# A change to a kernel

A Trainium2 kernel in raw Bass. Each change is traced through the code before it is run; then its result is given, and at the end why.

## The inputs

From the reference program:

~~~python
D_MODEL = 2048
BATCH = 1
SEQ = 512
DEPTH = 1
HEAD_DIM = 64
N_HEADS_A = 16
N_HEADS_B = 16
N_KV_B = 2
REP_B = N_HEADS_B // N_KV_B
D_A = N_HEADS_A * HEAD_DIM
D_B = N_HEADS_B * HEAD_DIM
D_KV_B = N_KV_B * HEAD_DIM
D_MIX = D_A + D_B
IN_COLS = 3 * D_A + D_B + 2 * D_KV_B
N_ALIBI = N_HEADS_A + N_HEADS_B
DILATED_CFG = ((128, 1), (512, 4), (2048, 16))
SWA_WINDOW = 128
BLK = 128
D_FF = -(-(8 * D_MODEL) // (3 * 256)) * 256
EPS = 1e-6
kernel_name = "hybrid_dilated_swa_sink_alibi"
_drawn_inputs = setup_inputs
def setup_inputs(seed: int = 0) -> dict:
    key = jax.random.key(seed)
    ks = jax.random.split(key, 12)
    f32 = jnp.float32
    x = jax.random.normal(ks[0], (BATCH, SEQ, D_MODEL), f32)
    attn_norm = 1.0 + 0.05 * jax.random.normal(ks[1], (DEPTH, D_MODEL), f32)
    w_in = jax.random.normal(ks[2], (DEPTH, D_MODEL, IN_COLS), f32) * D_MODEL ** -0.5
    sinks = 0.5 * jax.random.normal(ks[3], (DEPTH, N_HEADS_B), f32)
    out_norm_a = 1.0 + 0.05 * jax.random.normal(ks[4], (DEPTH, D_A), f32)
    out_norm_b = 1.0 + 0.05 * jax.random.normal(ks[5], (DEPTH, D_B), f32)
    w_out = jax.random.normal(ks[6], (DEPTH, D_MIX, D_MODEL), f32) * D_MIX ** -0.5
    ffn_norm = 1.0 + 0.05 * jax.random.normal(ks[7], (DEPTH, D_MODEL), f32)
    w_gate = jax.random.normal(ks[8], (DEPTH, D_MODEL, D_FF), f32) * D_MODEL ** -0.5
    w_up = jax.random.normal(ks[9], (DEPTH, D_MODEL, D_FF), f32) * D_MODEL ** -0.5
    w_down = jax.random.normal(ks[10], (DEPTH, D_FF, D_MODEL), f32) * D_FF ** -0.5
    final_norm = 1.0 + 0.05 * jax.random.normal(ks[11], (D_MODEL,), f32)
    return {"x": x, "attn_norm": attn_norm, "w_in": w_in, "sinks": sinks,
            "out_norm_a": out_norm_a, "out_norm_b": out_norm_b, "w_out": w_out,
            "ffn_norm": ffn_norm, "w_gate": w_gate, "w_up": w_up, "w_down": w_down,
            "final_norm": final_norm}
def setup_inputs(seed=0):
    import zlib
    import numpy as np
    out = dict(_drawn_inputs(seed))
    spreads = {}
    factors = {}
    for name, (base, spread) in spreads.items():
        noise = np.random.default_rng([zlib.crc32(name.encode()), seed]).standard_normal(out[name].shape)
        drawn = base * np.exp(spread * noise) if base else spread * noise
        out[name] = __import__('jax').numpy.asarray(drawn.astype(out[name].dtype))
    for name, factor in factors.items():
        out[name] = (out[name] * factor).astype(out[name].dtype)
    return out
~~~

## The kernel

This version passes the check below. Parts that the changes do not touch are left out, as marked.

~~~python
import numpy as np
import concourse.bass as bass
from concourse import mybir
from concourse.alu_op_type import AluOpType as ALU
ACT = mybir.ActivationFunctionType
AX_X = mybir.AxisListType.X
F32 = mybir.dt.float32
F32R = mybir.dt.float32r
BYTES = 4
P = 128
SEQ = 512
D = 2048
DH = 64
HEADS = 16
D_A = HEADS * DH
D_KV = 2 * DH
IN_COLS = 3 * D_A + D_A + 2 * D_KV
FF = 5632
EPS = 1e-6
NT = SEQ // P
KD = D // P
NC = D // SEQ
PAIRS = HEADS // 2
RING = 4
AHEAD = RING - 1
UNIT = 512
WINDOW = 128
BIG = 1.0e30
FLOOR = 3.0e38
U_KVB = 0
U_PAIR = 8
U_OUT = U_PAIR + 16 * PAIRS
U_FFN = U_OUT + 64
STEPS_F = FF // SEQ
UNITS = U_FFN + 48 * STEPS_F
BANK_Q, BANK_K, BANK_V = 0, 1, 4
BANK_S = (2, 3)
BANK_PT, BANK_O = 5, 7
BANK_G = (0, 4, 6, 1)
BANK_X = (2, 3, 5, 7)
BANK_GATE, BANK_UP = (2, 5), (3, 7)
S_A = [(3, 2, 0, 0, 512, 768), (2, 3, 0, 0, 384, 384), (0, 3, 384, 0, 128, 0), (1, 2, 0, 0, 256, 128)]
S_B = [(0, 2, 0, 0, 128, 0), (1, 2, 128, 0, 256, 128), (2, 3, 0, 128, 256, 384), (3, 3, 256, 256, 256, 640)]
E_A = {b: (e, k0) for b, _, _, k0, _, e in S_A}
E_B = {b: (e, k0) for b, _, _, k0, _, e in S_B}
PT_A = [[(0, (0, 1, 2, 3), 0)], [(1, (1, 2, 3), 0), (3, (3,), 384)], [(2, (2, 3), 0)]]
PT_B = [[(0, (0, 1), 0), (1, (1, 2), 256)], [(2, (2, 3), 0), (3, (3,), 256)]]
ROUNDS = 10
HEAD = [("A", 0, 0), ("A", 1, 3), ("B", 0, 6), ("B", 1, 8)]
def build(nc, x, attn_norm, w_in, sinks, out_norm_a, out_norm_b, w_out, ffn_norm,
# ... lines 51 to 68 left out
    half = sb("half", [P, 8])
    tick = sb("tick", [P, 20])
    sums = sb("sums", [P, NT, NC])
    total = sb("total", [P, NT])
    mean = sb("mean", [P, 8])
    inv = sb("inv", [P, 8])
    raw = sb("raw", [P, RING, UNIT])
    w_hi = sb("w_hi", [P, RING, UNIT], F32R)
    w_lo = sb("w_lo", [P, RING, UNIT], F32R)
# ... lines 78 to 82 left out
    o_t = sb("o_t", [P, 2 * PAIRS, SEQ])
    place_g = spot[0]
    act_hi = sb("act_hi", [P, 4, SEQ], F32R)
    act_lo = sb("act_lo", [P, 4, SEQ], F32R)
    kb_all = sb("kb_all", [P, SEQ], at=place_g)
    vb_all = sb("vb_all", [P, NT, P], at=place_g + 2048)
    x_first = sb("x_first", [P, NT, D], at=place_o)
# ... lines 90 to 101 left out
    probs = [sb(f"probs{i}", [P, 10 * P]) for i in range(2)]
# ... lines 103 to 111 left out
    x_res = sb("x_res", [P, NT, D], at=place_x)
    y_a = sb("y_a", [P, NT, D], at=place_y)
    h2_lo = sb("h2_lo", [P, KD, SEQ], F32R, at=place_y)
    h2_hi = sb("h2_hi", [P, KD, SEQ], F32R, at=place_att)
    over = place_att + KD * SEQ * BYTES
    g_fin = sb("g_fin", [P, D], at=over)
    r2_bc = sb("r2_bc", [P, SEQ], at=over + 8192)
    r2_wide = sb("r2_wide", [P, NT, P], at=over + 10240)
    junk = sb("junk", [P, SEQ], at=over + 12288)
    gate_s = sb("gate_s", [P, SEQ], at=over + 14336)
    silu_s = sb("silu_s", [P, SEQ], at=over + 16384)
    up_s = sb("up_s", [P, SEQ], at=over + 18432)
    act_s = sb("act_s", [P, SEQ], at=over + 20480)
    bank = [nc.alloc_psum_tensor(f"bank{i}", [P, 512], F32) for i in range(8)]
    def sem(name):
        return nc.alloc_semaphore(name)
    raw_loaded = [sem(f"raw_loaded{i}") for i in range(RING)]
    w_hi_done, w_lo_done, w_used = sem("w_hi_done"), sem("w_lo_done"), sem("w_used")
    x_loaded = [sem(f"x_loaded{i}") for i in range(NC)]
    x_again = [sem(f"x_again{i}") for i in range(NC)]
    consts_loaded, ident_loaded, ones_done, gains_loaded = sem("consts_loaded"), sem("ident_loaded"), sem("ones_done"), sem("gains_loaded")
    xt_ready, xt_hi_done, xt_lo_done = sem("xt_ready"), sem("xt_hi_done"), sem("xt_lo_done")
    sq_done, total_done, mean_done, inv_done = sem("sq_done"), sem("total_done"), sem("mean_done"), sem("inv_done")
# ... lines 135 to 147 left out
    ssq_ready, act_hi_done, act_lo_done = sem("ssq_ready"), sem("act_hi_done"), sem("act_lo_done")
    grp_ready, grp_taken, y_done = sem("grp_ready"), sem("grp_taken"), sem("y_done")
    gu_ready, gu_taken, silu_done, act_done = sem("gu_ready"), sem("gu_taken"), sem("silu_done"), sem("act_done")
    neg_done, gfin_loaded = sem("neg_done"), sem("gfin_loaded")
    scaled, stored = sem("scaled"), sem("stored")
    w_in2, w_out2 = w_in[0], w_out[0]
    w_gate2, w_up2, w_down2 = w_gate[0], w_up[0], w_down[0]
    x2, out2 = x[0], out[0]
    gain_rows = probs[0]
    G_ATTN, G_FFN, G_OUT = 0, KD, 2 * KD
    block = nc.Block()
    block.__enter__()
    def col_in(kind, p):
        return {"q": 0, "k": D_A, "v": 2 * D_A, "qb": 3 * D_A}[kind] + p * P
    def ahead(v4, s):
        return (v4, AHEAD) if s == 0 else (v4 + 1, s - 1)
    def x_bank(k, base):
        return bank[(BANK_G if base and k >= KD - 4 else BANK_X)[k % 4]]
    def with_bank(blocks, i):
        return max(j for j, b in enumerate(blocks) if b[1] == blocks[i][1]) + 1
    def wait_group(eng, g, n, t, u4):
        if t < NT - 1:
            eng.wait_ge(grp_ready, 3 * (4 * g + n) + t + 1)
        else:
            eng.wait_ge(w_used, 4 * (u4 + n) + 4)
    @block.sync
    def _(sp):
        def load(u4, s, src, first=False):
            if not first:
                sp.wait_ge(w_lo_done, 4 * u4 - 3 + s)
            dst = raw[:, s, :]
            if len(src.shape) == 3:
                dst = dst.rearrange("p (k c) -> p k c", c=P)
            sp.dma_start(dst, src).then_inc(raw_loaded[s], 16)
        def tall(w, j, col):
            return w[512 * j:512 * (j + 1), bass.ds(col, P)].rearrange("(k p) c -> p k c", p=P)
        for j in range(4):
            load(0, j, tall(w_in2, j, 4 * D_A), first=True)
        for j in range(4):
            load(1, j, tall(w_in2, j, 4 * D_A + D_KV))
        with sp.Fori(0, PAIRS) as p:
            for c, kind in enumerate(("q", "k", "v", "qb")):
                for j in range(4):
                    load(U_PAIR // 4 + 4 * p + c, j, tall(w_in2, j, col_in(kind, p)))
        with sp.Fori(0, 4) as g:
            for n in range(NC):
                for k in range(4):
                    load(U_OUT // 4 + 4 * g + n, k, w_out2[bass.ds(g * 512 + P * k, P), 512 * n:512 * (n + 1)])
        with sp.Fori(0, STEPS_F) as i:
            for c in range(4):
                for h, w in enumerate((w_gate2, w_up2)):
                    for j in range(4):
                        load(U_FFN // 4 + 12 * i + 2 * c + h, j, tall(w, j, i * 512 + P * c))
            for n in range(NC):
                for k in range(4):
                    load(U_FFN // 4 + 12 * i + 8 + n, k,
                         w_down2[bass.ds(i * 512 + P * k, P), 512 * n:512 * (n + 1)])
        for t in range(NT):
            sp.wait_ge(scaled, t + 1)
            sp.dma_start(out2[P * t:P * (t + 1), :], x_res[:, t, :]).then_inc(stored, 16)
        sp.wait_ge(stored, 16 * NT)
    @block.tensor
    def _(pe):
        def three(out_ap, st_hi, st_lo, mv_hi, mv_lo, start, stop):
            nc.tensor.matmul(out_ap, st_hi, mv_hi, start=start, stop=False, skip_group_check=True)
            nc.tensor.matmul(out_ap, st_hi, mv_lo, start=False, stop=False, skip_group_check=True)
            return nc.tensor.matmul(out_ap, st_lo, mv_hi, start=False, stop=stop, skip_group_check=True)
        def turn_x(src, k, base):
            if base + k >= 4:
                pe.wait_ge(xt_lo_done, base + k - 3)
            b = x_bank(k, base)
            for t in range(NT):
                mm = nc.tensor.transpose(b[:, P * t:P * (t + 1)], src[:, t, P * k:P * (k + 1)], ident[:, :])
            mm.then_inc(xt_ready, 1)
# ... lines 222 to 226 left out
        def tall_unit(u4, j, b, hh, hl):
            pe.wait_ge(w_lo_done, 4 * u4 + j + 1)
            for k in range(4):
                ws = slice(P * k, P * (k + 1))
                mm = three(bank[b][:, :], w_hi[:, j, ws], w_lo[:, j, ws], hh[:, 4 * j + k, :], hl[:, 4 * j + k, :],
                           j == 0 and k == 0, j == 3 and k == 3)
            mm.then_inc(w_used, 1)
        def wide_unit(u4, s, g, split):
            n, k = s // 4, s % 4
            pe.wait_ge(w_lo_done, 4 * (u4 + n) + k + 1)
            if n == 0:
                pe.wait_ge(act_lo_done, split + k + 1)
            for t in range(NT):
                ts, b = slice(P * t, P * (t + 1)), bank[BANK_G[t]]
                if k == 0 and not (isinstance(g, int) and g == 0 and n == 0):
                    pe.wait_ge(grp_taken, 16 * g + 4 * n + t - 3)
                if k == 0 and isinstance(g, int) and g == 0 and n == 0:
                    pe.wait_ge(acc_taken, 2 + 4 * PAIRS if BANK_G[t] == BANK_K else 1 + 4 * PAIRS)
                nc.tensor.matmul(b[:, :], act_hi[:, k, ts], w_hi[:, k, :], start=k == 0, stop=False, skip_group_check=True)
                nc.tensor.matmul(b[:, :], act_hi[:, k, ts], w_lo[:, k, :], start=False, stop=False, skip_group_check=True)
                mm = nc.tensor.matmul(b[:, :], act_lo[:, k, ts], w_hi[:, k, :], start=False, stop=k == 3, skip_group_check=True)
                if k == 3 and t < NT - 1:
                    mm.then_inc(grp_ready, 1)
            mm.then_inc(w_used, 1)
# ... lines 251 to 354 left out
        def pair(p, a, kv):
            for c, b in enumerate((BANK_Q, BANK_K, BANK_V, BANK_K)):
                if c == 0:
                    pe.wait_ge(acc_taken, 1 if a is None else 4 * p - 1)
                if c in (1, 3):
                    pe.wait_ge(acc_taken, 4 * p + c + 1)
                if c == 2 and a is not None:
                    pe.wait_ge(acc_taken, 4 * p + 1)
                for j in range(4):
                    tall_unit(U_PAIR // 4 + 4 * p + c, j, b, h_hi, h_lo)
                    if a is not None:
                        attend(4 * c + j, a, kv)
                    if a is None and c == 0 and j == 1:
                        pe.wait_ge(acc_taken, 2)
                        turn_v().then_inc(vbt_ready, 1)
        pe.wait_ge(ident_loaded, 16)
        pe.wait_ge(gains_loaded, 16 * 4)
        rows = 2 * KD + 2 * PAIRS
        nc.tensor.transpose(bank[BANK_Q][:, 0:rows], gain_rows[0:rows, 0:P], ident[0:rows, 0:rows]).then_inc(gains_turned, 1)
        for k in range(8):
            if k % 4 == 0:
                pe.wait_ge(x_loaded[k // 4], 16)
            turn_x(x_first, k, 0)
        pe.wait_ge(gains_done, 1)
        for s in range(8):
            if s < 4:
                pe.wait_ge(xt_lo_done, 4 * s + 4)
            tall_unit(s // 4, s % 4, (BANK_Q, BANK_K)[s // 4], h_hi, h_lo)
            if s < 2:
                pe.wait_ge(x_loaded[2 + s], 16)
                for k in range(8 + 4 * s, 12 + 4 * s):
                    turn_x(x_first, k, 0)
            if s == 5:
                pe.wait_ge(xt_lo_done, KD)
                spread_r(squares[:, :].rearrange("p (t c) -> p t c", c=P), 1, BANK_PT)
# ... lines 390 to 396 left out
        for g in range(4):
            for s in range(16):
# ... lines 399 to 409 left out
                if g == 3 and s % 4 == 2 and s > 4:
                    n = s // 4 - 1
                    pe.wait_ge(grp_taken, 16 * g + 4 * n + 4)
                    for k in range(4 * n, 4 * n + 4):
                        turn_x(x_res, k, KD)
        def ffn(i, first):
            u = U_FFN // 4 + 12 * i
            for c in range(4):
                for h, banks in enumerate((BANK_GATE, BANK_UP)):
                    b = banks[c % 2]
                    if not first or c >= 2:
                        pe.wait_ge(gu_taken, 8 * i + 2 * c + h - 3)
                    elif b != BANK_X[3]:
                        pe.wait_ge(xt_lo_done, 2 * KD - 8 + BANK_X.index(b) + 1)
                    else:
                        pe.wait_ge(rbc_done, 2)
                    for j in range(4):
                        if first and c == 0 and h == 0:
                            pe.wait_ge(xt_lo_done, KD + 4 * j + 4)
                        tall_unit(u + 2 * c + h, j, b, h2_hi, h2_lo)
                        if first and c == 0 and h == 0 and j == 1:
                            pe.wait_ge(grp_taken, 64)
                            for k in range(12, KD):
                                turn_x(x_res, k, KD)
                        if first and c == 0 and h == 0 and j == 3:
                            pe.wait_ge(xt_lo_done, 2 * KD)
                            spread_r(r2_wide, 2, BANK_X[3])
            for s in range(16):
                wide_unit(u + 8, s, 4 + i, 16 + 4 * i)
        ffn(0, True)
        with pe.Fori(1, STEPS_F) as i:
            ffn(i, False)
    @block.scalar
    def _(act):
        def split(u4, s, wait_slot=True):
            act.wait_ge(raw_loaded[s], 16 * (u4 + 1))
            if wait_slot:
                act.wait_ge(w_used, 4 * u4 + s - 3)
            nc.scalar.activation(w_hi[:, s, :], raw[:, s, :], ACT.Copy).then_inc(w_hi_done, 1)
        def x_high(hi, k, base, g0):
            act.wait_ge(xt_ready, base + k + 1)
            nc.scalar.activation(hi[:, k, :], x_bank(k, base)[:, :], ACT.Copy,
                                 scale=gains[:, g0 + k:g0 + k + 1]).then_inc(xt_hi_done, 1)
        def x_square(src, n, out_ap, before):
            for t in range(NT):
                if before + 4 * n + t > 0:
                    act.wait_ge(sq_done, before + 4 * n + t)
                nc.scalar.activation(out_ap, src[:, t, 512 * n:512 * (n + 1)], ACT.Square,
                                     accum_out=sums[:, t, n:n + 1]).then_inc(sq_done, 1)
# ... lines 459 to 506 left out
        def attend(s, a):
            if s == 0 and not (isinstance(a, int) and a == 0):
                o_square(a - 1, 1)
            if s == 1:
                exps(a, 0, S_A[:3], 0)
            if s == 2:
                exps(a, 0, S_A[3:], 3)
            if s == 3:
                act.wait_ge(vt_ready, a + 1)
                if isinstance(a, int) and a == 0:
                    act.wait_ge(zero_done, 4)
                nc.scalar.activation(v_hi["A"][:, :, 0:4:3, :], bank[BANK_O][:, :].rearrange("p (t h d) -> p t h d", h=2, d=DH),
                                     ACT.Copy).then_inc(va_hi_done, 1)
            if s == 4:
                exps(a, 1, S_A[:3], 0)
            if s == 5:
                exps(a, 1, S_A[3:], 3)
                pt_high(a, 0, 0)
            if s == 6:
                pt_high(a, 0, 1)
            if s == 7:
                pt_high(a, 0, 2)
                exps(a, 2, S_B, 0)
            if s in (9, 10, 11):
                pt_high(a, 1, s - 9)
            if s == 11:
                exps(a, 3, S_B, 0)
            if s == 12:
                o_square(a, 0)
                pt_high(a, 2, 0)
            if s == 13:
                pt_high(a, 2, 1)
            if s in (14, 15):
                pt_high(a, 3, s - 14)
        def pair(p, a):
            for s in range(16):
                split(*ahead(U_PAIR // 4 + 4 * p + s // 4, s % 4))
                if a is not None:
                    attend(s, a)
                if s == 1 and a is not None:
                    high(q_hi["B"][:, :], proj[1][:, :], acc_taken, 4 * p + 2, qb_hi_done)
                if s == 5:
                    if a is not None:
                        act.wait_ge(s_ready, 16 * a + 8)
                    high(q_hi["A"][:, :], proj[0][:, :], acc_taken, 4 * p + 3, qa_hi_done)
                if s == 8:
                    high(k_hi["A"][:, :], proj[1][:, :], acc_taken, 4 * p + 4, ka_hi_done)
                if s == 2 and a is None:
                    kv_high(0)
        act.dma_start(ident[:, :], c_ident).then_inc(ident_loaded, 16)
        for g, (src, r0, n) in enumerate(((attn_norm, 0, KD), (ffn_norm, KD, KD), (out_norm_a, 2 * KD, PAIRS),
                                          (out_norm_b, 2 * KD + PAIRS, PAIRS))):
            act.dma_start(gain_rows[r0:r0 + n, 0:P], src[0, :].rearrange("(k p) -> k p", p=P)).then_inc(gains_loaded, 16)
        for n in range(NC):
            act.dma_start(x_first[:, :, 512 * n:512 * (n + 1)],
                          x2[:, 512 * n:512 * (n + 1)].rearrange("(t p) c -> p t c", p=P)).then_inc(x_loaded[n], 16)
        for dst, src in ((dist, c_dist), (lnm, c_lnm), (band, c_band), (slope, c_slope), (sink, sinks[0, :].partition_broadcast(P))):
            act.dma_start(dst[:, :], src).then_inc(consts_loaded, 16)
        for u in range(4):
            split(0, u, wait_slot=False)
        act.wait_ge(gains_done, 1)
        for n in range(NC):
            for k in range(4 * n, 4 * n + 4):
                x_high(h_hi, k, 0, G_ATTN)
            if n >= 2:
                split(1, n - 2)
            act.wait_ge(x_loaded[n], 16)
            x_square(x_first, n, probs[1][:, 0:512], 0)
        for s in range(3, 8):
            split(*ahead(s // 4, s % 4))
        act.wait_ge(consts_loaded, 16 * 5)
        pair(0, None)
        pair(1, 0)
        with act.Fori(2, 5) as p:
# ... lines 581 to 591 left out
        for g in range(4):
            for s in range(16):
# ... lines 594 to 612 left out
                if g == 3 and s > 4 and s % 4 == 3:
                    for k in range(s - 7, s - 3):
                        x_high(h2_hi, k, KD, G_FFN)
        act.wait_ge(grp_taken, 64)
        x_square(x_res, 3, junk[:, :], 16)
        act.dma_start(g_fin[:, :], final_norm.partition_broadcast(P)).then_inc(gfin_loaded, 16)
        def ffn(i, first, last):
            for s in range(48):
                if not last or s < 48 - AHEAD:
                    split(*ahead(U_FFN // 4 + 12 * i + s // 4, s % 4))
                if first and s == 2:
                    for k in range(12, KD):
                        x_high(h2_hi, k, KD, G_FFN)
                if s < 32 and s % 8 == 5:
                    c = s // 8
                    act.wait_ge(gu_taken, 8 * i + 2 * c + 1)
                    if not (first and c == 0):
                        act.wait_ge(act_done, 4 * i + c)
                    nc.scalar.activation(silu_s[:, :], gate_s[:, :], ACT.Silu).then_inc(silu_done, 1)
                if s in (8, 16, 24, 32):
                    c = s // 8 - 1
                    act.wait_ge(act_done, 4 * i + c + 1)
                    nc.scalar.activation(act_hi[:, c, :], act_s[:, :], ACT.Copy).then_inc(act_hi_done, 1)
                if last and s >= 36 and s % 4 == 0:
                    n = (s - 36) // 4
                    act.wait_ge(grp_taken, 64 + 16 * (STEPS_F - 1) + 4 * n + 4)
                    x_square(x_res, n, junk[:, :], 32)
        ffn(0, True, False)
        with act.Fori(1, STEPS_F - 1) as i:
            ffn(i, False, False)
        ffn(STEPS_F - 1, False, True)
        act.wait_ge(grp_taken, 64 + 16 * STEPS_F)
        x_square(x_res, 3, junk[:, :], 32)
    @block.vector
    def _(dve):
        def split(u4, s):
            dve.wait_ge(w_hi_done, 4 * u4 + s + 1)
            nc.vector.tensor_tensor(w_lo[:, s, :], raw[:, s, :], w_hi[:, s, :].bitcast(F32), ALU.subtract).then_inc(w_lo_done, 1)
        def x_low(hi, lo, k, base, g0):
            dve.wait_ge(xt_hi_done, base + k + 1)
            nc.vector.scalar_tensor_tensor(lo[:, k, :], x_bank(k, base)[:, :], gains[:, g0 + k:g0 + k + 1],
                                           hi[:, k, :].bitcast(F32), ALU.mult, ALU.subtract).then_inc(xt_lo_done, 1)
        def low_half(dst, src, hi, q, count, done):
            dve.wait_ge(q, count)
            nc.vector.tensor_tensor(dst, src, hi.bitcast(F32), ALU.subtract).then_inc(done, 1)
# ... lines 658 to 717 left out
        def attend(s, a):
            if s == 0:
                if not (isinstance(a, int) and a == 0):
                    take_o(a - 1, 1)
                set_bias(a, 0)
            if s == 1:
                lows(a, 0, S_A[:3], 0)
            if s == 2:
                lows(a, 0, S_A[3:], 3)
            if s == 3:
                denominators(a, 0)
                low_half(v_lo["A"][:, :, 0:4:3, :], bank[BANK_O][:, :].rearrange("p (t h d) -> p t h d", h=2, d=DH),
                         v_hi["A"][:, :, 0:4:3, :], va_hi_done, a + 1, va_lo_done)
                set_bias(a, 1)
            if s == 4:
                lows(a, 1, S_A[:3], 0)
            if s == 5:
                lows(a, 1, S_A[3:], 3)
                pt_low(a, 0, 0)
            if s == 6:
                denominators(a, 1)
                pt_low(a, 0, 1)
                set_bias(a, 2)
            if s == 7:
                pt_low(a, 0, 2)
                lows(a, 2, S_B, 0)
            if s == 8:
                denominators(a, 2)
            if s in (9, 10, 11):
                pt_low(a, 1, s - 9)
            if s == 9:
                set_bias(a, 3)
            if s == 10:
                lows(a, 3, S_B, 0)
            if s == 12:
                denominators(a, 3)
                take_o(a, 0)
                pt_low(a, 2, 0)
            if s == 13:
                pt_low(a, 2, 1)
            if s in (14, 15):
                pt_low(a, 3, s - 14)
        def pair(p, a):
            u = U_PAIR + 16 * p
            for s in range(16):
                split(*ahead(U_PAIR // 4 + 4 * p + s // 4, s % 4))
                if s == 0 and a is not None:
                    dve.wait_ge(ka_lo_done, p)
                    take(proj[1][:, :], BANK_K, -0.125, u)
                if s == 0 and a is None:
                    take(proj[0][:, :], BANK_K, 1.0, u)
                if a is not None:
                    attend(s, a)
                if s == 1 and a is not None:
                    low_half(q_lo["B"][:, :], proj[1][:, :], q_hi["B"][:, :], qb_hi_done, p, qb_lo_done)
                if s == 2 and a is None:
                    kv_low(0)
                if s == 4:
                    if a is None:
                        dve.wait_ge(vbt_ready, 1)
                    else:
                        dve.wait_ge(vt_ready, p)
                    take(proj[0][:, :], BANK_Q, -0.125, u + 4)
                if s == 6:
                    low_half(q_lo["A"][:, :], proj[0][:, :], q_hi["A"][:, :], qa_hi_done, p + 1, qa_lo_done)
                if s == 8:
                    take(proj[1][:, :], BANK_K, 1.0, u + 8)
                    low_half(k_lo["A"][:, :], proj[1][:, :], k_hi["A"][:, :], ka_hi_done, p + 1, ka_lo_done)
                if s == 12:
                    take(proj[0][:, :], BANK_V, 1.0, u + 12)
        dve.wait_ge(gains_turned, 1)
        rows = 2 * KD + 2 * PAIRS
        nc.vector.tensor_copy(gains[:, :], bank[BANK_Q][:, 0:rows]).then_inc(gains_done, 1)
        for u in range(4):
            split(0, u)
        dve.wait_ge(gains_done, 1)
        for n in range(NC):
            for k in range(4 * n, 4 * n + 4):
                x_low(h_hi, h_lo, k, 0, G_ATTN)
            if n >= 2:
                split(1, n - 2)
        split(1, 2)
        dve.wait_ge(ones_done, 2)
# ... lines 801 to 821 left out
        def add_group(g, n, u4):
            cols = slice(512 * n, 512 * (n + 1))
            for t in range(NT):
                wait_group(dve, g, n, t, u4)
                b = bank[BANK_G[t]][:, :]
                xt, yt = x_res[:, t, cols], y_a[:, t, cols]
                if isinstance(g, int) and g == 0:
                    nc.vector.tensor_copy(yt, b).then_inc(grp_taken, 1)
                elif isinstance(g, int) and g == 1:
                    nc.vector.tensor_tensor(yt, b, yt, ALU.add).then_inc(grp_taken, 1)
                    if n == 0 and t == 0:
                        dve.wait_ge(inv_done, 2)
# ... lines 834 to 867 left out
                if g == 3 and s > 4 and s % 4 == 3:
                    for k in range(s - 7, s - 3):
                        x_low(h2_hi, h2_lo, k, KD, G_FFN)
        def ffn(i, first, last):
            u = U_FFN + 48 * i
            for s in range(48):
                if not last or s < 48 - AHEAD:
                    split(*ahead(U_FFN // 4 + 12 * i + s // 4, s % 4))
                if first and s == 2:
                    for k in range(12, KD):
                        x_low(h2_hi, h2_lo, k, KD, G_FFN)
                    row_means(2, 0)
                    widen_r(r2_wide, 2, 3)
                if first and s == 4:
                    dve.wait_ge(rbc_ready, 2)
                    nc.vector.tensor_copy(r2_bc[:, :], bank[BANK_X[3]][:, :]).then_inc(rbc_done, 1)
                    dve.wait_ge(rbc_done, 2)
                if s < 32 and s % 8 == 4:
                    c = s // 8
                    dve.wait_ge(w_used, u + s)
                    if not (first and c == 0):
                        dve.wait_ge(silu_done, 4 * i + c)
                    nc.vector.tensor_tensor(gate_s[:, :], bank[BANK_GATE[c % 2]][:, :], r2_bc[:, :], ALU.mult).then_inc(gu_taken, 1)
                if s in (8, 16, 24, 32):
                    c = s // 8 - 1
                    dve.wait_ge(w_used, u + s)
                    nc.vector.tensor_tensor(up_s[:, :], bank[BANK_UP[c % 2]][:, :], r2_bc[:, :], ALU.mult).then_inc(gu_taken, 1)
                    dve.wait_ge(gu_taken, 8 * i + 2 * c + 2)
                    dve.wait_ge(silu_done, 4 * i + c + 1)
                    if not (first and c == 0):
                        dve.wait_ge(act_lo_done, 16 + 4 * i + c)
                    nc.vector.tensor_tensor(act_s[:, :], up_s[:, :], silu_s[:, :], ALU.mult).then_inc(act_done, 1)
                if s in (9, 17, 25, 33):
                    c = s // 8 - 1
                    low_half(act_lo[:, c, :], act_s[:, :], act_hi[:, c, :], act_hi_done, 16 + 4 * i + c + 1, act_lo_done)
                if s >= 32 and s % 4 == 3:
                    add_group(4 + i, (s - 32) // 4, u // 4 + 8)
        ffn(0, True, False)
        with dve.Fori(1, STEPS_F - 1) as i:
            ffn(i, False, False)
        ffn(STEPS_F - 1, False, True)
        row_means(3, 0)
        dve.wait_ge(inv_done, 4)
        dve.wait_ge(gfin_loaded, 16)
        for t in range(NT):
            nc.vector.scalar_tensor_tensor(x_res[:, t, :], x_res[:, t, :], inv[:, t:t + 1], g_fin[:, :],
                                           ALU.mult, ALU.mult).then_inc(scaled, 1)
    @block.gpsimd
    def _(pool):
        def invert(count, n):
            pool.wait_ge(mean_done, count)
            nc.gpsimd.tensor_tensor(inv[:, 0:n], mean[:, 0:n], half[:, 0:n], ALU.pow).then_inc(inv_done, 1)
        def scale_rows(a, h):
            pool.wait_ge(inv_den_done, 4 * a + h + 1)
            nc.gpsimd.tensor_tensor(tick[:, 16 + h:17 + h], half[:, 0:1], half[:, 0:1], ALU.add)
            for b, _, _, _, keys, e in (S_A if HEAD[h][0] == "A" else S_B):
                row = probs[h % 2][:, e:e + keys]
                nc.gpsimd.tensor_scalar(row, row, inv_den[:, 4 * h + b:4 * h + b + 1], 1.0, ALU.mult, ALU.mult).then_inc(p_ready, 1)
        def add_squares(a, j):
            s = sq_sum["AB"[j]][:, :]
            pool.wait_ge(o_sq_done, 2 * a + j + 1)
            nc.gpsimd.tensor_tensor(s, s, squares[:, :], ALU.add).then_inc(sq_added, 1)
        def attend(a):
            if not (isinstance(a, int) and a == 0):
                add_squares(a - 1, 1)
            scale_rows(a, 0)
            scale_rows(a, 1)
            scale_rows(a, 2)
            scale_rows(a, 3)
            add_squares(a, 0)
        nc.gpsimd.memset(ones[:, :], 1.0).then_inc(ones_done, 1)
        nc.gpsimd.memset(half[:, :], -0.5).then_inc(ones_done, 1)
        for kind in "AB":
            for v in (v_hi, v_lo):
                nc.gpsimd.memset(v[kind][:, :, 1:3, :].bitcast(F32), 0.0).then_inc(zero_done, 1)
        for kind in "AB":
            nc.gpsimd.memset(sq_sum[kind][:, :], 0.0).then_inc(zero_done, 1)
        pool.wait_ge(ones_done, 2)
        pool.wait_ge(zero_done, 6)
        invert(1, NT)
        attend(0)
        with pool.Fori(1, PAIRS) as a:
            attend(a)
        add_squares(PAIRS - 1, 1)
        invert(2, 8)
        invert(3, NT)
        invert(4, NT)
    block.__exit__(None, None, None)
def constants():
    i = np.arange(P)[:, None]
# ... lines 958 to 965 left out
    slope = np.tile(np.concatenate([s[0::2], s[1::2]])[None, :], (P, 1)).astype(np.float32)
    return {"c_dist": dist, "c_lnm": lnm, "c_band": band, "c_slope": np.ascontiguousarray(slope),
            "c_ident": np.eye(P, dtype=np.float32)}
INPUTS = ["x", "attn_norm", "w_in", "sinks", "out_norm_a", "out_norm_b", "w_out", "ffn_norm",
          "w_gate", "w_up", "w_down", "final_norm"]
def kernel(**inputs):
# ... lines 972 to 977 left out
    for name, a in given.items():
        arrays[f"in_{name}"] = a
        args[name] = nc.dram_tensor(f"in_{name}", a.shape, mybir.dt.from_np(a.dtype), kind="ExternalInput").ap()
    args["out"] = nc.dram_tensor("out_x", (1, SEQ, D), F32, kind="ExternalOutput").ap()
# ... lines 982 to 985 left out
~~~

## The check

Each version is built for the chip and then run in the instruction-level simulator with its race detector on. The run must end, and the outputs must be finite and agree with the reference within bounds. A version can fail by a data race, a semaphore race, a deadlock, NaN or inf, wrong values, a read of memory that it has not written, or a refusal by the build. The simulator fills memory that was never written with NaN and refuses most reads of bytes that still belong to an earlier tile.

## Change 1, to the kernel above

~~~diff
--- before.py
+++ after.py
@@ -39,6 +39,8 @@
 BANK_G = (0, 4, 6, 1)
 BANK_X = (2, 3, 5, 7)
 BANK_GATE, BANK_UP = (2, 5), (3, 7)
+LAST = [(t, n) for n in range(NC) for t in (0, 1)] + [(t, n) for t in (2, 3) for n in range(NC)]
+LAST_BANK = (0, 4, 6, 1, 2, 3, 5, 7)
 S_A = [(3, 2, 0, 0, 512, 768), (2, 3, 0, 0, 384, 384), (0, 3, 384, 0, 128, 0), (1, 2, 0, 0, 256, 128)]
 S_B = [(0, 2, 0, 0, 128, 0), (1, 2, 128, 0, 256, 128), (2, 3, 0, 128, 256, 384), (3, 3, 256, 256, 256, 640)]
 E_A = {b: (e, k0) for b, _, _, k0, _, e in S_A}
@@ -127,7 +129,7 @@
         return nc.alloc_semaphore(name)
     raw_loaded = [sem(f"raw_loaded{i}") for i in range(RING)]
     w_hi_done, w_lo_done, w_used = sem("w_hi_done"), sem("w_lo_done"), sem("w_used")
-    x_loaded = [sem(f"x_loaded{i}") for i in range(NC)]
+    x_loaded = [sem(f"x_loaded{i}") for i in range(2 * NC)]
     x_again = [sem(f"x_again{i}") for i in range(NC)]
     consts_loaded, ident_loaded, ones_done, gains_loaded = sem("consts_loaded"), sem("ident_loaded"), sem("ones_done"), sem("gains_loaded")
     xt_ready, xt_hi_done, xt_lo_done = sem("xt_ready"), sem("xt_hi_done"), sem("xt_lo_done")
@@ -150,6 +152,7 @@
     gu_ready, gu_taken, silu_done, act_done = sem("gu_ready"), sem("gu_taken"), sem("silu_done"), sem("act_done")
     neg_done, gfin_loaded = sem("neg_done"), sem("gfin_loaded")
     scaled, stored = sem("scaled"), sem("stored")
+    last_ready, gained, scaled_act = sem("last_ready"), sem("gained"), sem("scaled_act")
     w_in2, w_out2 = w_in[0], w_out[0]
     w_gate2, w_up2, w_down2 = w_gate[0], w_up[0], w_down[0]
     x2, out2 = x[0], out[0]
@@ -163,6 +166,12 @@
         return (v4, AHEAD) if s == 0 else (v4 + 1, s - 1)
     def x_bank(k, base):
         return bank[(BANK_G if base and k >= KD - 4 else BANK_X)[k % 4]]
+    def group_bank(n, t, ffn):
+        return bank[(BANK_X if ffn and n % 2 else BANK_G)[t]]
+    def last_weights(n, k):
+        if n == 0:
+            return w_hi[:, k, :], w_lo[:, k, :]
+        return h2_hi[:, 4 * n + k, :], h2_lo[:, 4 * n + k, :]
     def with_bank(blocks, i):
         return max(j for j, b in enumerate(blocks) if b[1] == blocks[i][1]) + 1
     def wait_group(eng, g, n, t, u4):
@@ -181,8 +190,11 @@
             sp.dma_start(dst, src).then_inc(raw_loaded[s], 16)
         def tall(w, j, col):
             return w[512 * j:512 * (j + 1), bass.ds(col, P)].rearrange("(k p) c -> p k c", p=P)
-        for j in range(4):
-            load(0, j, tall(w_in2, j, 4 * D_A), first=True)
+        for n in range(2 * NC):
+            cols = slice(256 * n, 256 * (n + 1))
+            sp.dma_start(x_first[:, :, cols], x2[:, cols].rearrange("(t p) c -> p t c", p=P)).then_inc(x_loaded[n], 16)
+            if n % 2:
+                load(0, n // 2, tall(w_in2, n // 2, 4 * D_A), first=True)
         for j in range(4):
             load(1, j, tall(w_in2, j, 4 * D_A + D_KV))
         with sp.Fori(0, PAIRS) as p:
@@ -202,10 +214,12 @@
                 for k in range(4):
                     load(U_FFN // 4 + 12 * i + 8 + n, k,
                          w_down2[bass.ds(i * 512 + P * k, P), 512 * n:512 * (n + 1)])
-        for t in range(NT):
+        for t in range(NT - 1):
             sp.wait_ge(scaled, t + 1)
             sp.dma_start(out2[P * t:P * (t + 1), :], x_res[:, t, :]).then_inc(stored, 16)
-        sp.wait_ge(stored, 16 * NT)
+        sp.wait_ge(scaled, NT)
+        sp.dma_start(out2[P * (NT - 1):SEQ, 0:D // 2], x_res[:, NT - 1, 0:D // 2]).then_inc(stored, 16)
+        sp.wait_ge(stored, 16 * (NT + 1))
     @block.tensor
     def _(pe):
         def three(out_ap, st_hi, st_lo, mv_hi, mv_lo, start, stop):
@@ -231,14 +245,19 @@
                 mm = three(bank[b][:, :], w_hi[:, j, ws], w_lo[:, j, ws], hh[:, 4 * j + k, :], hl[:, 4 * j + k, :],
                            j == 0 and k == 0, j == 3 and k == 3)
             mm.then_inc(w_used, 1)
-        def wide_unit(u4, s, g, split):
+        def wide_unit(u4, s, g, split, ffn=False):
             n, k = s // 4, s % 4
             pe.wait_ge(w_lo_done, 4 * (u4 + n) + k + 1)
             if n == 0:
                 pe.wait_ge(act_lo_done, split + k + 1)
             for t in range(NT):
-                ts, b = slice(P * t, P * (t + 1)), bank[BANK_G[t]]
-                if k == 0 and not (isinstance(g, int) and g == 0 and n == 0):
+                ts, b = slice(P * t, P * (t + 1)), group_bank(n, t, ffn)
+                if k == 0 and ffn:
+                    if n == 1 and t == 0:
+                        pe.wait_ge(gu_taken, 8 * (g - 3))
+                    if n != 1:
+                        pe.wait_ge(grp_taken, 16 * g + 4 * n + t - 7)
+                elif k == 0 and not (isinstance(g, int) and g == 0 and n == 0):
                     pe.wait_ge(grp_taken, 16 * g + 4 * n + t - 3)
                 if k == 0 and isinstance(g, int) and g == 0 and n == 0:
                     pe.wait_ge(acc_taken, 2 + 4 * PAIRS if BANK_G[t] == BANK_K else 1 + 4 * PAIRS)
@@ -372,8 +391,8 @@
         rows = 2 * KD + 2 * PAIRS
         nc.tensor.transpose(bank[BANK_Q][:, 0:rows], gain_rows[0:rows, 0:P], ident[0:rows, 0:rows]).then_inc(gains_turned, 1)
         for k in range(8):
-            if k % 4 == 0:
-                pe.wait_ge(x_loaded[k // 4], 16)
+            if k % 2 == 0:
+                pe.wait_ge(x_loaded[k // 2], 16)
             turn_x(x_first, k, 0)
         pe.wait_ge(gains_done, 1)
         for s in range(8):
@@ -381,8 +400,9 @@
                 pe.wait_ge(xt_lo_done, 4 * s + 4)
             tall_unit(s // 4, s % 4, (BANK_Q, BANK_K)[s // 4], h_hi, h_lo)
             if s < 2:
-                pe.wait_ge(x_loaded[2 + s], 16)
                 for k in range(8 + 4 * s, 12 + 4 * s):
+                    if k % 2 == 0:
+                        pe.wait_ge(x_loaded[k // 2], 16)
                     turn_x(x_first, k, 0)
             if s == 5:
                 pe.wait_ge(xt_lo_done, KD)
@@ -412,13 +432,15 @@
                     pe.wait_ge(grp_taken, 16 * g + 4 * n + 4)
                     for k in range(4 * n, 4 * n + 4):
                         turn_x(x_res, k, KD)
-        def ffn(i, first):
+        def ffn(i, first, last=False):
             u = U_FFN // 4 + 12 * i
             for c in range(4):
                 for h, banks in enumerate((BANK_GATE, BANK_UP)):
                     b = banks[c % 2]
-                    if not first or c >= 2:
+                    if c >= 2:
                         pe.wait_ge(gu_taken, 8 * i + 2 * c + h - 3)
+                    elif not first:
+                        pe.wait_ge(grp_taken, 16 * (4 + i) - 3 + BANK_X.index(b))
                     elif b != BANK_X[3]:
                         pe.wait_ge(xt_lo_done, 2 * KD - 8 + BANK_X.index(b) + 1)
                     else:
@@ -434,11 +456,36 @@
                         if first and c == 0 and h == 0 and j == 3:
                             pe.wait_ge(xt_lo_done, 2 * KD)
                             spread_r(r2_wide, 2, BANK_X[3])
-            for s in range(16):
-                wide_unit(u + 8, s, 4 + i, 16 + 4 * i)
+            if not last:
+                for s in range(16):
+                    wide_unit(u + 8, s, 4 + i, 16 + 4 * i, ffn=True)
+        def last_products(g, u):
+            for m, (t, n) in enumerate(LAST):
+                if m % 2 and m < 8:
+                    continue
+                todo = [(m, t), (m + 1, t + 1)] if m < 8 else [(m, t)]
+                for k in range(4):
+                    if m < 8:
+                        pe.wait_ge(w_lo_done, 4 * (u + 8 + n) + k + 1)
+                    if m == 0:
+                        pe.wait_ge(act_lo_done, 4 * g + k + 1)
+                    for mi, ti in todo:
+                        if k == 0 and mi < 8:
+                            pe.wait_ge(grp_taken, 16 * g - 7 + BANK_G.index(LAST_BANK[mi]) if mi < 4 else 16 * g)
+                            if mi == 4:
+                                pe.wait_ge(gu_taken, 8 * STEPS_F)
+                        elif k == 0:
+                            pe.wait_ge(grp_taken, 16 * g + mi - 7)
+                        b, ts = bank[LAST_BANK[mi % 8]], slice(P * ti, P * (ti + 1))
+                        wh, wl = last_weights(n, k)
+                        mm = three(b[:, :], act_hi[:, k, ts], act_lo[:, k, ts], wh, wl, k == 0, k == 3)
+                        if k == 3:
+                            mm.then_inc(last_ready, 1)
         ffn(0, True)
-        with pe.Fori(1, STEPS_F) as i:
+        with pe.Fori(1, STEPS_F - 1) as i:
             ffn(i, False)
+        ffn(STEPS_F - 1, False, last=True)
+        last_products(3 + STEPS_F, U_FFN // 4 + 12 * (STEPS_F - 1))
     @block.scalar
     def _(act):
         def split(u4, s, wait_slot=True):
@@ -557,23 +604,25 @@
         for g, (src, r0, n) in enumerate(((attn_norm, 0, KD), (ffn_norm, KD, KD), (out_norm_a, 2 * KD, PAIRS),
                                           (out_norm_b, 2 * KD + PAIRS, PAIRS))):
             act.dma_start(gain_rows[r0:r0 + n, 0:P], src[0, :].rearrange("(k p) -> k p", p=P)).then_inc(gains_loaded, 16)
-        for n in range(NC):
-            act.dma_start(x_first[:, :, 512 * n:512 * (n + 1)],
-                          x2[:, 512 * n:512 * (n + 1)].rearrange("(t p) c -> p t c", p=P)).then_inc(x_loaded[n], 16)
         for dst, src in ((dist, c_dist), (lnm, c_lnm), (band, c_band), (slope, c_slope), (sink, sinks[0, :].partition_broadcast(P))):
             act.dma_start(dst[:, :], src).then_inc(consts_loaded, 16)
-        for u in range(4):
-            split(0, u, wait_slot=False)
         act.wait_ge(gains_done, 1)
         for n in range(NC):
             for k in range(4 * n, 4 * n + 4):
                 x_high(h_hi, k, 0, G_ATTN)
-            if n >= 2:
+            if n < 2:
+                split(0, 2 * n, wait_slot=False)
+                split(0, 2 * n + 1, wait_slot=False)
+            else:
                 split(1, n - 2)
-            act.wait_ge(x_loaded[n], 16)
-            x_square(x_first, n, probs[1][:, 0:512], 0)
+            act.wait_ge(x_loaded[2 * n], 16)
+            act.wait_ge(x_loaded[2 * n + 1], 16)
+            if n > 0:
+                x_square(x_first, n - 1, probs[1][:, 0:512], 0)
         for s in range(3, 8):
             split(*ahead(s // 4, s % 4))
+            if s == 3:
+                x_square(x_first, 3, probs[1][:, 0:512], 0)
         act.wait_ge(consts_loaded, 16 * 5)
         pair(0, None)
         pair(1, 0)
@@ -616,10 +665,16 @@
         act.wait_ge(grp_taken, 64)
         x_square(x_res, 3, junk[:, :], 16)
         act.dma_start(g_fin[:, :], final_norm.partition_broadcast(P)).then_inc(gfin_loaded, 16)
+        def squares_of(m0, count):
+            for m in range(m0, m0 + count):
+                t, n = LAST[m]
+                act.wait_ge(grp_taken, 16 * (3 + STEPS_F) + m + 1)
+                act.wait_ge(sq_done, 32 + m)
+                nc.scalar.activation(junk[:, :], x_res[:, t, 512 * n:512 * (n + 1)], ACT.Square,
+                                     accum_out=sums[:, t, n:n + 1]).then_inc(sq_done, 1)
         def ffn(i, first, last):
-            for s in range(48):
-                if not last or s < 48 - AHEAD:
-                    split(*ahead(U_FFN // 4 + 12 * i + s // 4, s % 4))
+            for s in range(32 if last else 48):
+                split(*ahead(U_FFN // 4 + 12 * i + s // 4, s % 4))
                 if first and s == 2:
                     for k in range(12, KD):
                         x_high(h2_hi, k, KD, G_FFN)
@@ -633,16 +688,29 @@
                     c = s // 8 - 1
                     act.wait_ge(act_done, 4 * i + c + 1)
                     nc.scalar.activation(act_hi[:, c, :], act_s[:, :], ACT.Copy).then_inc(act_hi_done, 1)
-                if last and s >= 36 and s % 4 == 0:
-                    n = (s - 36) // 4
-                    act.wait_ge(grp_taken, 64 + 16 * (STEPS_F - 1) + 4 * n + 4)
-                    x_square(x_res, n, junk[:, :], 32)
         ffn(0, True, False)
         with act.Fori(1, STEPS_F - 1) as i:
             ffn(i, False, False)
         ffn(STEPS_F - 1, False, True)
-        act.wait_ge(grp_taken, 64 + 16 * STEPS_F)
-        x_square(x_res, 3, junk[:, :], 32)
+        u4 = U_FFN // 4 + 12 * STEPS_F - 4
+        split(u4, AHEAD)
+        act.wait_ge(act_done, 4 * STEPS_F)
+        nc.scalar.activation(act_hi[:, 3, :], act_s[:, :], ACT.Copy).then_inc(act_hi_done, 1)
+        act.wait_ge(w_used, 4 * u4)
+        done = 0
+        for j in range(4, 16):
+            act.wait_ge(raw_loaded[j % 4], 16 * (u4 + j // 4 + 1))
+            nc.scalar.activation(h2_hi[:, j, :], raw[:, j % 4, :], ACT.Copy).then_inc(w_hi_done, 1)
+            if j in (9, 13):
+                squares_of(done, 2)
+                done += 2
+        squares_of(done, 16 - done)
+        act.wait_ge(inv_done, 7)
+        act.wait_ge(gained, NC)
+        nc.scalar.activation(x_res[:, NT - 1, D // 2:D], o_t[:, 2:4, :].rearrange("p a c -> p (a c)"), ACT.Copy,
+                             scale=inv[:, NT - 1:NT]).then_inc(scaled_act, 1)
+        act.wait_ge(scaled_act, 1)
+        act.dma_start(out2[P * (NT - 1):SEQ, D // 2:D], x_res[:, NT - 1, D // 2:D]).then_inc(stored, 16)
     @block.vector
     def _(dve):
         def split(u4, s):
@@ -788,13 +856,14 @@
         dve.wait_ge(gains_turned, 1)
         rows = 2 * KD + 2 * PAIRS
         nc.vector.tensor_copy(gains[:, :], bank[BANK_Q][:, 0:rows]).then_inc(gains_done, 1)
-        for u in range(4):
-            split(0, u)
         dve.wait_ge(gains_done, 1)
         for n in range(NC):
             for k in range(4 * n, 4 * n + 4):
                 x_low(h_hi, h_lo, k, 0, G_ATTN)
-            if n >= 2:
+            if n < 2:
+                split(0, 2 * n)
+                split(0, 2 * n + 1)
+            else:
                 split(1, n - 2)
         split(1, 2)
         dve.wait_ge(ones_done, 2)
@@ -823,7 +892,7 @@
             cols = slice(512 * n, 512 * (n + 1))
             for t in range(NT):
                 wait_group(dve, g, n, t, u4)
-                b = bank[BANK_G[t]][:, :]
+                b = group_bank(n, t, not isinstance(g, int) or g >= 4)[:, :]
                 xt, yt = x_res[:, t, cols], y_a[:, t, cols]
                 if isinstance(g, int) and g == 0:
                     nc.vector.tensor_copy(yt, b).then_inc(grp_taken, 1)
@@ -868,11 +937,20 @@
                 if g == 3 and s > 4 and s % 4 == 3:
                     for k in range(s - 7, s - 3):
                         x_low(h2_hi, h2_lo, k, KD, G_FFN)
+        def take_up(i, c, first):
+            dve.wait_ge(w_used, U_FFN + 48 * i + 8 * (c + 1))
+            nc.vector.tensor_tensor(up_s[:, :], bank[BANK_UP[c % 2]][:, :], r2_bc[:, :], ALU.mult).then_inc(gu_taken, 1)
+            dve.wait_ge(gu_taken, 8 * i + 2 * c + 2)
+            dve.wait_ge(silu_done, 4 * i + c + 1)
+            if not (first and c == 0):
+                dve.wait_ge(act_lo_done, 16 + 4 * i + c)
+            nc.vector.tensor_tensor(act_s[:, :], up_s[:, :], silu_s[:, :], ALU.mult).then_inc(act_done, 1)
+        def act_low_ffn(i, c):
+            low_half(act_lo[:, c, :], act_s[:, :], act_hi[:, c, :], act_hi_done, 16 + 4 * i + c + 1, act_lo_done)
         def ffn(i, first, last):
             u = U_FFN + 48 * i
-            for s in range(48):
-                if not last or s < 48 - AHEAD:
-                    split(*ahead(U_FFN // 4 + 12 * i + s // 4, s % 4))
+            for s in range(32 if last else 48):
+                split(*ahead(U_FFN // 4 + 12 * i + s // 4, s % 4))
                 if first and s == 2:
                     for k in range(12, KD):
                         x_low(h2_hi, h2_lo, k, KD, G_FFN)
@@ -889,34 +967,70 @@
                         dve.wait_ge(silu_done, 4 * i + c)
                     nc.vector.tensor_tensor(gate_s[:, :], bank[BANK_GATE[c % 2]][:, :], r2_bc[:, :], ALU.mult).then_inc(gu_taken, 1)
                 if s in (8, 16, 24, 32):
-                    c = s // 8 - 1
-                    dve.wait_ge(w_used, u + s)
-                    nc.vector.tensor_tensor(up_s[:, :], bank[BANK_UP[c % 2]][:, :], r2_bc[:, :], ALU.mult).then_inc(gu_taken, 1)
-                    dve.wait_ge(gu_taken, 8 * i + 2 * c + 2)
-                    dve.wait_ge(silu_done, 4 * i + c + 1)
-                    if not (first and c == 0):
-                        dve.wait_ge(act_lo_done, 16 + 4 * i + c)
-                    nc.vector.tensor_tensor(act_s[:, :], up_s[:, :], silu_s[:, :], ALU.mult).then_inc(act_done, 1)
+                    take_up(i, s // 8 - 1, first)
                 if s in (9, 17, 25, 33):
-                    c = s // 8 - 1
-                    low_half(act_lo[:, c, :], act_s[:, :], act_hi[:, c, :], act_hi_done, 16 + 4 * i + c + 1, act_lo_done)
+                    act_low_ffn(i, s // 8 - 1)
                 if s >= 32 and s % 4 == 3:
                     add_group(4 + i, (s - 32) // 4, u // 4 + 8)
         ffn(0, True, False)
         with dve.Fori(1, STEPS_F - 1) as i:
             ffn(i, False, False)
         ffn(STEPS_F - 1, False, True)
-        row_means(3, 0)
-        dve.wait_ge(inv_done, 4)
+        last, u4 = STEPS_F - 1, U_FFN // 4 + 12 * STEPS_F - 4
+        split(u4, AHEAD)
+        take_up(last, 3, False)
+        act_low_ffn(last, 3)
         dve.wait_ge(gfin_loaded, 16)
-        for t in range(NT):
+        def add_last(m):
+            t, n = LAST[m]
+            cols = slice(512 * n, 512 * (n + 1))
+            dve.wait_ge(last_ready, m + 1)
+            nc.vector.tensor_tensor(x_res[:, t, cols], bank[LAST_BANK[m % 8]][:, :], x_res[:, t, cols], ALU.add).then_inc(grp_taken, 1)
+            if t == NT - 1:
+                dve.wait_ge(grp_taken, 16 * (3 + STEPS_F) + m + 1)
+                nc.vector.tensor_tensor(o_t[:, n, :], x_res[:, t, cols], g_fin[:, cols], ALU.mult).then_inc(gained, 1)
+        def finish_mean(t, squares_done):
+            dve.wait_ge(sq_done, 32 + squares_done)
+            nc.vector.tensor_reduce(total[:, t:t + 1], sums[:, t, :], AX_X, ALU.add).then_inc(total_done, 1)
+            dve.wait_ge(total_done, 3 + t)
+            nc.vector.tensor_scalar(mean[:, t:t + 1], total[:, t:t + 1], 1.0 / D, EPS, ALU.mult, ALU.add).then_inc(mean_done, 1)
+        def finish_rows(t):
+            dve.wait_ge(inv_done, 4 + t)
             nc.vector.scalar_tensor_tensor(x_res[:, t, :], x_res[:, t, :], inv[:, t:t + 1], g_fin[:, :],
                                            ALU.mult, ALU.mult).then_inc(scaled, 1)
+        m = 0
+        for j in range(4, 16):
+            dve.wait_ge(w_hi_done, 4 * u4 + j + 1)
+            nc.vector.tensor_tensor(h2_lo[:, j, :], raw[:, j % 4, :], h2_hi[:, j, :].bitcast(F32), ALU.subtract).then_inc(w_lo_done, 1)
+            if j in (7, 11, 15):
+                add_last(m)
+                add_last(m + 1)
+                m += 2
+        add_last(6)
+        add_last(7)
+        finish_mean(0, 8)
+        finish_mean(1, 8)
+        add_last(8)
+        add_last(9)
+        finish_rows(0)
+        add_last(10)
+        add_last(11)
+        finish_rows(1)
+        finish_mean(2, 12)
+        add_last(12)
+        finish_rows(2)
+        for m in range(13, 16):
+            add_last(m)
+        finish_mean(3, 16)
+        dve.wait_ge(inv_done, 7)
+        dve.wait_ge(gained, NC)
+        nc.vector.tensor_scalar(x_res[:, NT - 1, 0:D // 2], o_t[:, 0:2, :].rearrange("p a c -> p (a c)"),
+                                inv[:, NT - 1:NT], None, ALU.mult).then_inc(scaled, 1)
     @block.gpsimd
     def _(pool):
-        def invert(count, n):
+        def invert(count, cols):
             pool.wait_ge(mean_done, count)
-            nc.gpsimd.tensor_tensor(inv[:, 0:n], mean[:, 0:n], half[:, 0:n], ALU.pow).then_inc(inv_done, 1)
+            nc.gpsimd.tensor_tensor(inv[:, cols], mean[:, cols], half[:, cols], ALU.pow).then_inc(inv_done, 1)
         def scale_rows(a, h):
             pool.wait_ge(inv_den_done, 4 * a + h + 1)
             nc.gpsimd.tensor_tensor(tick[:, 16 + h:17 + h], half[:, 0:1], half[:, 0:1], ALU.add)
@@ -944,14 +1058,15 @@
             nc.gpsimd.memset(sq_sum[kind][:, :], 0.0).then_inc(zero_done, 1)
         pool.wait_ge(ones_done, 2)
         pool.wait_ge(zero_done, 6)
-        invert(1, NT)
+        invert(1, slice(0, NT))
         attend(0)
         with pool.Fori(1, PAIRS) as a:
             attend(a)
         add_squares(PAIRS - 1, 1)
-        invert(2, 8)
-        invert(3, NT)
-        invert(4, NT)
+        invert(2, slice(0, 2 * NT))
+        invert(3, slice(0, NT))
+        for t in range(NT):
+            invert(4 + t, slice(t, t + 1))
     block.__exit__(None, None, None)
 def constants():
     i = np.arange(P)[:, None]
~~~

### Trace

1. Hunks in the diff's order.
- `LAST`, `LAST_BANK`: order and banks of the last 16 output groups.
- `x_loaded` grows to 8; `last_ready`, `gained`, `scaled_act` are new.
- `group_bank`, `last_weights`: odd FFN groups use banks 2, 3, 5, 7; late weights lie in `h2_hi`/`h2_lo`.
- Sync: x arrives as 256-column chunks interleaved with the first weights; the last store is halved.
- PE: new waits in `wide_unit`, `x_loaded[k // 2]`, new waits in `ffn`, `last_products`, loop 1..9 plus a last call.
- ACT: start reordered, `squares_of`, a tail writing `h2_hi[:, 4:16]` and half the last row block.
- DVE: start reordered, `take_up`, `act_low_ffn`, a tail with `add_last`, `finish_mean`, `finish_rows`.
- Pool: `invert` takes a slice; four single-column inversions.

2. Startup loads. Chunk n covers columns 256n..256n+255, so transpose k needs chunk k//2. PE waits at k=0,2,4,6 and, in the second loop, at 8,10,12,14. ACT waits chunks 2n and 2n+1, then squares block n-1, whose chunks were awaited one turn earlier. Block 3 is squared after the loop. Each chunk has its own semaphore, so no sum of two transfers can satisfy a wait early.

3. Can the new startup order deadlock? PE turns k=0..7; k=4..7 need `xt_lo_done` 1..4, from ACT and DVE turn n=0. PE then wants `w_lo_done` 1; both engines split (0,0) and (0,1) after k=3. K=8..11 need lows 5..8, produced at n=1 with no PE unit required. `split(1, 0)` waits `w_used` 1 and `split(1, 1)` waits 2, units PE issues before turning 8..11 and 12..15. At s=3 ACT performs `ahead(0,3)` = (1,2), needing `w_used` 3; PE's unit 2 has its split from n=1. Then block 3 is squared, bringing `sq_done` to 16. The body of `row_means` is left out; its printed predecessor `split(1, 2)` is supplied before the square. No cycle.

4. FFN banks, even groups. For n=0 bank `BANK_G[t]` was last used by group n=2 of g-1, count 16(g-1)+8+t+1 = 16g+t-7, exactly the wait. For n=2 the need is 16g+t+1, and the wait gives 16g+8+t-7, the same. At g=4 the previous group used BANK_G at n=3, and the wait 57+t looks short. `ffn(0, True)` closes it: PE waits `grp_taken` 64 and later `xt_lo_done` 2*KD, before any wide unit.

5. Odd groups. N=1 waits `gu_taken` 8*(g-3) = 8(i+1), all gate and up reads of this step. N=3 needs 16g+4+t+1 and waits 16g+12+t-7, equal. The next step's first gate and up products wait 16g-3+index for banks 2, 3, 5, 7; group n=3, t of the former step ends at 16(g-1)+12+t+1 = 16g-3+t. With i=1: 77, 78, 79, 80. With i=10: 221..224. For c>=2 the older `gu_taken` wait remains.

6. Does `add_group` read the same bank? Its test `not isinstance(g, int) or g >= 4` is true for 4 and for a loop expression, false for 0..3, matching `ffn=True`. Its remaining body is partly left out. Progress: PE n=3 needs n=1 taken, done by DVE at s=39, whose preceding split is unit 42 and needs only `w_used` 39. The next step's wait needs DVE at s=47, whose split needs `w_used` 47, reached before the end of n=3.

7. Last step weights. G=14, and u4 is the fourth-unit index of the down weights. The loop ends at s=31 with split (u4,2); `split(u4, AHEAD)` adds slot 3. For j=4 ACT waits `raw_loaded[0]` 16(u4+2), the load for u4+1. Sync issues that load after `w_lo_done` 4u4+1, after both readers of raw slot 0. For j=15 the wait is 16(u4+4). `w_hi_done` goes to 4u4+j+1, as DVE expects; DVE's increment gives PE's `4 * (u + 8 + n) + k + 1`.

8. Are h2 tiles still being read? `act.wait_ge(w_used, 4 * u4)` comes after all 32 tall units. DVE's `h2_lo` write follows `w_hi_done` from that ACT work, so it inherits this order. Row 4n+k for n=1..3 is 4..15, exactly the rows written; n=0 reads the ring.

9. `last_products` banks. Entries 0..3 wait 217..220 on banks 0, 4, 6, 1, the n=2 frees. Entries 4..7 wait 224 and `gu_taken` 88. Entries 8..15 wait 16g+mi-7: at 8, 225; at 15, 232. That is the read of entry mi-8. Each bank holds one open accumulation with `k == 0` as start, so interleaving two banks does not clear another group's bits. `act_lo_done` 57..60 matches 16+4*10+c+1.

10. Tail interleaving by hand. ACT does j=4..9, then waits `grp_taken` 226. DVE does j=4..7 and then `add_last(0)`, `(1)`, giving 226; their products need only the ring and act halves. ACT does 10..13, then waits 228; DVE has done 8..11 and entries 2, 3. ACT does 14, 15; DVE does 12..15, then 4..7. ACT squares 4..7 and `sq_done` reaches 40, as `finish_mean(0, 8)` asks. Entries 0..7 are all four column groups of t=0 and 1; 8..11 are t=2, and 12..15 t=3. No cycle.

11. Same-engine read after write on DVE: the Trainium skill's page "VectorE: DVE Perf Modes" says its DRAIN does not make this safe. `add_last` reads x_res written in g=13; PE's waits cover that write and `last_ready` carries it back. The multiply into `o_t` waits `grp_taken` 224+m+1. Mean waits `total_done` 3+t; two earlier `row_means` calls fit this, its body being left out. `finish_rows` follows squares through `inv_done`. Safe on the printed counts.

12. Inversions: `mean_done` 4+t gives `inv_done` 4+t; Pool's program reaches them in t order. Slices stay within eight columns.

13. Last row block. `gained` reaches 4. ACT and DVE both wait inv 7 and gained 4, so squares and gain multiplies of t=3 are finished; they write disjoint halves. The old readers of `o_t` precede the FFN. The view [P,2,512] to [P,1024] is contiguous. Scalar `[P,1]` operands are legal. The `None` second scalar is plausible for a one-operation form. ACT's DMA waits `scaled_act`. Stores total five increments of 16, and 80 is required, so a mixed partial sum cannot pass.

14. `junk` writes are chained by `sq_done` 32+m, and the earlier squares end at 32. `g_fin` is waited before its first use. Removed x loads on ACT have replacements on sync with every printed consumer moved.

15. Forecast: no fault is found. The riskiest access is the overwrite of `h2_hi` with down weights, closed by `act.wait_ge(w_used, 4 * u4)`; next are the odd FFN banks, closed by `gu_taken` and the 16g-3 waits. Residual doubt lies in left-out helper counts and the `None` operand.

Verdict before the run: it passes the check (chance of passing: 88 in 100).

### Result

The version passed the check.

## Why change 1 passed

A near version deadlocked:

~~~text
DeadlockException: Deadlock detected!
simulate(): machine quiescent with 45 timeline(s) still parked — deadlock:
  core 0 I-10007: parked on SemWait { wait: SyncWait { sync_type: semaphore, id: 104, ant_name: Some("w_hi_done"), wait_mode: sem_ge_imm, wait_value: Some(719), wait_reg: None }, receive_overhead_ns: 7 }
  core 0 I-10193: parked on SemWait { wait: SyncWait { sync_type: semaphore, id: 128, ant_name: Some("mean_done"), wait_mode: sem_ge_imm, wait_value: Some(4), wait_reg: None }, receive_overhead_ns: 35 }
[cut]
~~~

From that version to this one:

~~~diff
--- before.py
+++ after.py
@@ -702,5 +702,5 @@
             act.wait_ge(raw_loaded[j % 4], 16 * (u4 + j // 4 + 1))
             nc.scalar.activation(h2_hi[:, j, :], raw[:, j % 4, :], ACT.Copy).then_inc(w_hi_done, 1)
-            if j % 4 == 1:
+            if j in (9, 13):
                 squares_of(done, 2)
                 done += 2
~~~

The tightest place is the last-step crossing of the ACT and DVE streams. With `U_FFN` = 200, `u4` = 200/4 + 12·11 − 4 = 178, so 4·`u4` = 712. DVE runs `add_last(0)` and `add_last(1)` only after j = 7, which needs `w_hi_done` 720. ACT's first `squares_of(0, 2)` needs `grp_taken` 225 and 226, which only those two calls give.

`if j in (9, 13):` puts that wait after ACT has already issued the copies for j = 4..9. DVE can then finish j = 7 and both additions. The second wait, 228, comes after j = 13, and DVE needs ACT only up to j = 11 for it.

The near version's `if j % 4 == 1:` also fires at j = 5. ACT then waits for `grp_taken` 225 with its count at 718. DVE waits for 712 + 6 + 1 = 719, the j = 6 copy that stands behind ACT's wait. This is the message's `w_hi_done` 719. The `mean_done` 4 wait is the downstream `invert(4 + t, slice(t, t + 1))` on Pool. ACT's own parked wait is cut from the message, but the code pins it: the copy for j = 6 can be missing only while ACT stands at the `squares_of(0, 2)` before it, since its load waits only for `w_lo_done` 715, which DVE has passed.

The deciding rule comes from the code: a wait in an engine's stream may not stand before the increment its own release needs.

The trace in hindsight. Step 10 decided it: it ran ACT j = 4..9 against DVE j = 4..7 and reached 226, then 228, and sq_done 40. Step 15 ranked the `h2_hi` overwrite as riskiest, while the near version broke at the crossing that step 10 had closed; moving the trigger to j = 5 was not considered. Steps 3, 6 and 11 lean on left-out bodies (`row_means`, `add_group`), and step 13 calls the `None` operand "plausible", a guess. The pass settles for the checker that the build accepts `None` and that those helper counts fit. It settles nothing about a chip, which was not run.

To carry over. When two engines' tail loops are interleaved by hand, compute for each inserted wait the last increment its producer needs from the waiting engine, and check that the increment is issued before the wait. Here j = 7 had to precede `squares_of(0, 2)`.
